# A change to a kernel

A Trainium2 kernel in Tile for eight cores. Each change is traced through the code before it is run; then its result is given, and at the end why.

## The inputs

From the reference program:

~~~python
D_MODEL = 1024
BATCH = 1
SEQ = 2048
DEPTH = 1
D_MIX = D_MODEL
D_A = D_MIX // 2
D_B = D_MIX - D_A
CHUNK = 128
H_A = 4
HD_A = D_A // H_A
H_B = 4
HD_B = D_B // H_B
CONV_W = 31
D_FF = 4 * D_MODEL
IN_COLS = 2 * D_A + 2 * D_B
EPS = 1e-6
kernel_name = "hybrid_sgu_conformer_conv_block"
_drawn_inputs = setup_float32
def setup_float32(seed: int = 0) -> dict:
    key = jax.random.key(0)
    ks = jax.random.split(key, 20)
    f32 = jnp.float32
    nrm = lambda k, shape, scale: jax.random.normal(k, shape, f32) * scale
    return {
        "x": jax.random.normal(ks[0], (BATCH, SEQ, D_MODEL), f32),
        "norm1_g": 1.0 + nrm(ks[1], (DEPTH, D_MODEL), 0.05),
        "w_in": nrm(ks[2], (DEPTH, D_MODEL, IN_COLS), D_MODEL ** -0.5),
        "sgu_ln_g": 1.0 + nrm(ks[3], (DEPTH, D_A), 0.05),
        "sgu_ln_b": nrm(ks[4], (DEPTH, D_A), 0.02),
        "sgu_w": nrm(ks[5], (DEPTH, H_A, CHUNK, CHUNK), CHUNK ** -0.5),
        "sgu_b": 1.0 + nrm(ks[6], (DEPTH, H_A, CHUNK), 0.1),
        "conv_w": nrm(ks[7], (DEPTH, CONV_W, D_B), CONV_W ** -0.5),
        "conv_b": nrm(ks[8], (DEPTH, D_B), 0.02),
        "conv_ln_g": 1.0 + nrm(ks[9], (DEPTH, D_B), 0.05),
        "conv_ln_b": nrm(ks[10], (DEPTH, D_B), 0.02),
        "w_out": nrm(ks[11], (DEPTH, D_MIX, D_MODEL), D_MIX ** -0.5),
        "norm2_g": 1.0 + nrm(ks[12], (DEPTH, D_MODEL), 0.05),
        "w_ff1": nrm(ks[13], (DEPTH, D_MODEL, D_FF), D_MODEL ** -0.5),
        "w_ff2": nrm(ks[14], (DEPTH, D_FF, D_MODEL), D_FF ** -0.5),
        "final_g": 1.0 + nrm(ks[15], (D_MODEL,), 0.05),
    }
def setup_float32(seed=0):
    import zlib
    import numpy as np
    out = dict(_drawn_inputs(seed))
    spreads = {}
    factors = {'sgu_ln_g': 4.247,
     'sgu_ln_b': 24.792,
     'conv_b': 4.045,
     'conv_ln_b': 7.055,
     'conv_ln_g': 3.636,
     'sgu_b': 2.922}
    for name, (base, spread) in spreads.items():
        noise = np.random.default_rng([zlib.crc32(name.encode()), seed]).standard_normal(out[name].shape)
        drawn = base * np.exp(spread * noise) if base else spread * noise
        out[name] = __import__('jax').numpy.asarray(drawn.astype(out[name].dtype))
    for name, factor in factors.items():
        out[name] = (out[name] * factor).astype(out[name].dtype)
    return out
def setup_inputs():
    return {k: jnp.asarray(v).astype(jnp.bfloat16) for k, v in setup_float32(0).items()}
~~~

## The kernel

This version passes the check below.

~~~python
import numpy as np
from concourse import bass, mybir
from concourse.libnrt import PhysicalAddress, get_dma_mask_from_physical, logical_to_physical_core_id
BF = mybir.dt.bfloat16
F32 = mybir.dt.float32
ACT = mybir.ActivationFunctionType
ALU = mybir.AluOpType
PE = mybir.EngineType.PE
ORDERED = {mybir.EngineType.PE, mybir.EngineType.Activation, mybir.EngineType.DVE}
EPS = 1e-6
TOK = 256
HALO = 32
SPANS = (("A", 0, 128, 1), ("B", 128, 64, 2), ("C", 192, 32, 4), ("D", 224, 32, 4))
NT = TOK + HALO
def input_shard_spec():
    return {}
def kernel(tc, ins, outs):
    nc = tc.nc
    out = outs[0]
    pid = nc.partition_id()
    prev = (pid + 7) % 8
    eye = np.eye(128, dtype=np.float32)
    tabA_np = np.concatenate([eye, np.triu(np.ones((128, 128), dtype=np.float32))], axis=1)
    S_np = np.zeros((128, 4, 128), dtype=np.float32)
    for i in range(4):
        for p in range(128):
            S_np[p, i, :] = -0.5 / 128
            S_np[p, i, 32 * i + p % 32] += 0.5
    I32_np = np.tile(np.eye(32, dtype=np.float32), (4, 1))
    tabB_np = np.concatenate([S_np.reshape(128, 512), I32_np], axis=1)
    pair_np = np.concatenate([np.tile(np.eye(64, dtype=np.float32), (2, 2)), np.tile(np.eye(32, dtype=np.float32), (4, 4))], axis=1) / 1024.0
    mask_np = np.ones((8, 128), dtype=np.float32)
    mask_np[0] = 0.0
    tabA_d = nc.inline_tensor(tabA_np, name="c_tabA")
    tabB_d = nc.inline_tensor(tabB_np, name="c_tabB")
    pair_d = nc.inline_tensor(pair_np, name="c_pair")
    mask_d = nc.inline_tensor(mask_np, name="c_mask")
    xr = ins["x"][0]
    with (
        tc.sbuf_pool(name="const", bufs=1) as cp,
        tc.sbuf_pool(name="w", bufs=11) as wp,
        tc.sbuf_pool(name="act", bufs=1) as ap,
        tc.sbuf_pool(name="tmp", bufs=2) as tp,
        tc.psum_pool(name="ps", bufs=8) as pp,
        tc.manual_schedule(engines=ORDERED),
    ):
        def psum(shape, dtype, name):
            return pp.tile(shape, dtype, name=name, tag="ps")
        xt = ap.tile([128, 2, 1024], BF, name="xt")
        xh = ap.tile([HALO, 1024], BF, name="xh")
        for t in range(2):
            nc.sync.dma_start(out=xt[:, t, :], in_=xr[bass.ds(pid * TOK + t * 128, 128), :])
        nc.sync.dma_start(out=xh[:], in_=xr[bass.ds(prev * TOK + (TOK - HALO), HALO), :])
        tabA = cp.tile([128, 256], BF, name="tabA")
        nc.gpsimd.dma_start(out=tabA[:], in_=tabA_d[:, :])
        ident = tabA[:, 0:128]
        tril = tabA[:, 128:256]
        vecs = ap.tile([32, 128], BF, name="vecs")
        vrow = {"norm1_g": 0, "norm2_g": 8}
        def load_vec(eng, nme, n):
            eng.dma_start(out=vecs[vrow[nme]:vrow[nme] + n, :], in_=ins[nme].rearrange("o (k p) -> (o k) p", p=128))
        load_vec(nc.scalar, "norm1_g", 8)
        cwr = ap.tile([124, 128], BF, name="cwr")
        nc.scalar.dma_start(out=cwr[:], in_=ins["conv_w"].rearrange("o k (c p) -> (o k c) p", p=128))
        load_vec(nc.scalar, "norm2_g", 8)
        hmask = cp.tile([HALO, 1], F32, name="hmask")
        nc.gpsimd.dma_start(out=hmask[:], in_=mask_d[bass.ds(pid, 1), 0:HALO].rearrange("o p -> p o"))
        tabB = cp.tile([128, 544], BF, name="tabB")
        nc.gpsimd.dma_start(out=tabB[:], in_=tabB_d[:, :])
        hvec = ap.tile([16, 128], BF, name="hvec")
        sgw = ap.tile([128, 4, 128], BF, name="sgw")
        sgb = ap.tile([1, 4, 128], BF, name="sgb")
        lng = cp.tile([128, 512], BF, name="lng")
        lnb = cp.tile([128, 512], BF, name="lnb")
        fgB = cp.tile([128, 1024], BF, name="fgB")
        fgq = {"A": fgB, "B": cp.tile([128, 512], BF, name="fg2"), "C": cp.tile([128, 256], BF, name="fg4")}
        fgq["D"] = fgq["C"]
        pairm = cp.tile([128, 256], F32, name="pairm")
        for i, nme in enumerate(("conv_b", "conv_ln_g", "conv_ln_b")):
            nc.gpsimd.dma_start(out=hvec[4 * i:4 * i + 4, :], in_=ins[nme].rearrange("o (k p) -> (o k) p", p=128))
        nc.gpsimd.dma_start(out=sgw[:], in_=ins["sgu_w"].rearrange("o h t s -> t (o h) s"))
        win_r = ins["w_in"].rearrange("o (k p) c -> p (o k) c", p=128)
        W = {}
        for nme in ("gate", "val", "v", "u"):
            W[nme] = wp.tile([128, 8, 512], BF, name="w_" + nme, tag="w")
        for nme, c0, h in (("gate", 1536, 0), ("val", 1024, 0), ("gate", 1536, 1), ("val", 1024, 1), ("v", 512, 0), ("v", 512, 1), ("u", 0, 0), ("u", 0, 1)):
            nc.sync.dma_start(out=W[nme][:, :, h * 256:(h + 1) * 256], in_=win_r[:, :, c0 + h * 256:c0 + (h + 1) * 256])
        wout_r = ins["w_out"].rearrange("o (k p) c -> p (o k) c", p=128)
        wo = []
        for n in range(2):
            wt = wp.tile([128, 8, 512], BF, name=f"wo{n}", tag="w")
            nc.sync.dma_start(out=wt[:], in_=wout_r[:, :, n * 512:(n + 1) * 512])
            wo.append(wt)
        w1_r = ins["w_ff1"].rearrange("o (k p) c -> p (o k) c", p=128)
        w1 = []
        for n in range(8):
            wt = wp.tile([128, 8, 512], BF, name=f"w1_{n}", tag="w")
            nc.sync.dma_start(out=wt[:], in_=w1_r[:, :, n * 512:(n + 1) * 512])
            w1.append(wt)
        w2_r = ins["w_ff2"].rearrange("o (k p) c -> p (o k) c", p=128)
        w2 = []
        for n in range(8):
            wt = wp.tile([128, 4, 1024], BF, name=f"w2_{n}", tag="w")
            nc.sync.dma_start(out=wt[:], in_=w2_r[:, n * 4:(n + 1) * 4, :])
            w2.append(wt)
        V, A, G, T = nc.vector, nc.scalar, nc.gpsimd, nc.tensor
        warm = cp.tile([128, 256], BF, name="warm")
        V.memset(warm[:], 0.0)
        ones1 = cp.tile([1, 128], BF, name="ones1")
        V.memset(ones1[:], 1.0)
        onesb = cp.tile([128, 128], BF, name="onesb")
        V.memset(onesb[:], 1.0)
        onesc = cp.tile([128, 1], BF, name="onesc")
        V.memset(onesc[:], 1.0 / 128)
        mhalf = cp.tile([128, 4], F32, name="mhalf")
        V.memset(mhalf[:], -0.5)
        epsc = cp.tile([128, 1], F32, name="epsc")
        V.memset(epsc[:], EPS)
        pwm = psum([128, 256], F32, "pwm")
        def busy(n):
            for _ in range(n):
                T.matmul(pwm[:], warm[:, 0:128], warm[:], start=True, stop=True)
        A.preload_act_table_set("sqrt_and_others")
        busy(25)
        junk = ap.tile([128, 1024], BF, name="junk")
        junk2 = ap.tile([128, 1024], BF, name="junk2")
        ss = cp.tile([128, 8], F32, name="ss")
        rr = cp.tile([128, 4], F32, name="rr")
        dr = ap.tile([128, 2, 128], BF, name="dr")
        drh = ap.tile([HALO, HALO], BF, name="drh")
        vc = cp.tile([128, 16], F32, name="vc")
        g1c = vc[:, 0:8]
        g2c = vc[:, 8:16]
        cwT = cp.tile([128, 31, 4], BF, name="cwT")
        def stats(src, P, i):
            A.activation(junk[:P, 0:512], src[:, 0:512], ACT.Square, accum_out=ss[:P, 2 * i:2 * i + 1])
            V.scalar_tensor_tensor(junk2[:P, 0:512], src[:, 512:1024], 1.0, src[:, 512:1024], ALU.mult, ALU.mult, accum_out=ss[:P, 2 * i + 1:2 * i + 2])
            V.tensor_scalar(ss[:P, 2 * i + 1:2 * i + 2], ss[:P, 2 * i + 1:2 * i + 2], 1.0 / 1024, EPS, ALU.mult, ALU.add)
            A.activation(rr[:P, i:i + 1], ss[:P, 2 * i:2 * i + 1], ACT.Sqrt, scale=1.0 / 1024, bias=ss[:P, 2 * i + 1:2 * i + 2])
        hT = ap.tile([128, 8, NT], BF, name="hT")
        pv = psum([128, 32], BF, "pv")
        T.transpose(pv[:, :16], vecs[:16, :], ident[:16, :16])
        V.tensor_copy(vc[:], pv[:, :16])
        pt = {}
        for t in range(2):
            for h in range(2):
                pt[t, h] = psum([128, 4, 128], F32, f"pt{t}{h}")
        def xT(t):
            for h in range(2):
                for kk in range(4):
                    k = 4 * h + kk
                    T.matmul(pt[t, h][:, kk, :], xt[:, t, k * 128:(k + 1) * 128], dr[:, t, :], start=True, stop=True)
        def hT_out(t):
            cs = slice(HALO + t * 128, HALO + (t + 1) * 128)
            for kk in (0, 2):
                V.tensor_tensor(hT[:, kk:kk + 2, cs], pt[t, 0][:, kk:kk + 2, :], g1c[:, kk:kk + 2].unsqueeze(2).broadcast_to([128, 2, 128]), ALU.mult)
            for kk in range(4):
                A.activation(hT[:, 4 + kk, cs], pt[t, 1][:, kk, :], ACT.Copy, scale=g1c[:, 4 + kk:5 + kk])
        for t in range(2):
            stats(xt[:, t, :], 128, t)
            V.reciprocal(rr[:, t:t + 1], rr[:, t:t + 1])
            V.tensor_scalar(dr[:, t, :], ident, rr[:, t:t + 1], None, ALU.mult)
            xT(t)
            busy(8)
        stats(xh[:], HALO, 2)
        V.reciprocal(rr[:HALO, 2:3], rr[:HALO, 2:3])
        V.tensor_scalar(drh[:], ident[:HALO, :HALO], rr[:HALO, 2:3], hmask[:], ALU.mult, ALU.mult)
        ph = psum([128, 8, HALO], F32, "ph")
        for k in range(8):
            T.matmul(ph[:, k, :], xh[:, k * 128:(k + 1) * 128], drh[:], start=True, stop=True)
        busy(8)
        hT_out(0)
        V.tensor_tensor(hT[:, :, 0:HALO], ph[:], g1c.unsqueeze(2).broadcast_to([128, 8, HALO]), ALU.mult)
        hT_out(1)
        pcw = psum([128, 124], BF, "pcw")
        T.transpose(pcw[:], cwr[:], ident[:124, :124])
        V.tensor_copy(cwT[:].rearrange("p k c -> p (k c)"), pcw[:])
        A.preload_act_table_set("gelu_and_others")
        I32 = tabB[:, 512:544]
        dgt = ap.tile([128, 4, 31, 32], BF, name="dgt", tag="e1")
        def build_dg(eng, c):
            eng.tensor_tensor(dgt[:, c], I32.unsqueeze(1).broadcast_to([128, 31, 32]),
                              cwT[:, :, c:c + 1].broadcast_to([128, 31, 32]), ALU.mult)
        build_dg(V, 0)
        build_dg(G, 2)
        build_dg(G, 3)
        G.dma_start(out=sgb[:], in_=ins["sgu_b"][:, :, :])
        G.dma_start(out=lng[:], in_=ins["sgu_ln_g"][:, :].broadcast_to([128, 512]))
        G.dma_start(out=lnb[:], in_=ins["sgu_ln_b"][:, :].broadcast_to([128, 512]))
        fg = ins["final_g"][:].unsqueeze(0)
        G.dma_start(out=fgB[:], in_=fg.broadcast_to([128, 1024]))
        for pc_, g_ in (("B", 2), ("C", 4)):
            q_, w_ = 128 // g_, 1024 // g_
            for n in range(g_):
                G.dma_start(out=fgq[pc_][q_ * n:q_ * n + q_, :], in_=fg[:, n * w_:(n + 1) * w_].broadcast_to([q_, w_]))
        G.dma_start(out=pairm[:], in_=pair_d[:, :])
        g = ap.tile([128, 4, NT], BF, name="g")
        pbuf = ap.tile([128, 2, 4, 512], BF, name="pbuf", tag="e0")
        vn = ap.tile([128, 2, 512], BF, name="vn")
        mixT = ap.tile([128, 8, TOK], BF, name="mixT")
        u = ap.tile([128, 4, TOK], BF, name="u")
        def gate_val(c):
            pg = psum([128, NT], F32, "pg")
            for k in range(8):
                T.matmul(pg[:], W["gate"][:, k, c * 128:(c + 1) * 128], hT[:, k, :], start=k == 0, stop=k == 7)
            th = tp.tile([128, NT], BF, name="th")
            A.activation(th[:], pg[:], ACT.Tanh, scale=0.5)
            pvl = psum([128, NT], F32, "pvl")
            for k in range(8):
                T.matmul(pvl[:], W["val"][:, k, c * 128:(c + 1) * 128], hT[:, k, :], start=k == 0, stop=k == 7)
            V.scalar_tensor_tensor(g[:, c, :], th[:], 1.0, pvl[:], ALU.add, ALU.mult)
        banks = {}
        def conv(c):
            p, c2 = divmod(c, 2)
            if c2 == 0:
                banks[p] = [psum([128, 2, TOK], F32, f"cv{i}") for i in range(4)]
            for q in range(8):
                for j in range(4):
                    k = 4 * q + j
                    if k > 30:
                        continue
                    for i in range(4):
                        r = slice(32 * i, 32 * i + 32)
                        T.matmul(banks[p][i][32 * j:32 * j + 32, c2, :], dgt[r, c, k, :], g[r, c, k + 2:k + 2 + TOK],
                                 start=q == 0, stop=(q == 7 or k == 27), tile_position=(32 * i, 32 * j))
        def conv_out(p):
            for i in range(4):
                src = banks[p][i][:].rearrange("p c t -> p (c t)")
                if i % 2 == 0:
                    A.copy(pbuf[:, p, i, :], src)
                else:
                    V.tensor_copy(pbuf[:, p, i, :], src)
        pvv = {}
        def vproj(t, ks):
            if 0 in ks:
                pvv[t] = psum([128, 512], F32, "pvv")
            for k in ks:
                T.matmul(pvv[t][:], hT[:, k, HALO + t * 128:HALO + (t + 1) * 128], W["v"][:, k, :], start=k == 0, stop=k == 7)
        def v_norm(t):
            gv = tp.tile([128, 512], F32, name="gv", tag="t2k", bufs=6)
            A.activation(gv[:], pvv[t][:], ACT.Gelu)
            st = tp.tile([128, 6], F32, name="st")
            mv = tp.tile([128, 2], F32, name="mv")
            rs = tp.tile([128, 1], F32, name="rs")
            V.bn_stats(st[:], gv[:])
            V.bn_aggr(mv[:], st[:])
            V.tensor_scalar(rs[:], mv[:, 1:2], EPS, None, ALU.add)
            G.tensor_tensor(rs[:], rs[:], mhalf[:, 0:1], ALU.pow)
            vtmp = tp.tile([128, 512], F32, name="vtmp", tag="t2k", bufs=6)
            V.scalar_tensor_tensor(vtmp[:], gv[:], mv[:, 0:1], lng[:], ALU.subtract, ALU.mult)
            V.scalar_tensor_tensor(vn[:, t, :], vtmp[:], rs[:], lnb[:], ALU.mult, ALU.add)
        pu = {}
        def uproj(c):
            c2 = c % 2
            if c2 == 0:
                pu[c // 2] = psum([128, 2, TOK], F32, "pu")
            for k in range(8):
                T.matmul(pu[c // 2][:, c2, :], W["u"][:, k, c * 128:(c + 1) * 128], hT[:, k, HALO:], start=k == 0, stop=k == 7)
            if c2 == 1:
                A.activation(u[:, c - 1:c + 1, :], pu[c // 2][:], ACT.Gelu)
        def mix(c):
            pm = psum([128, 2, TOK], F32, "pm")
            for c2 in range(2):
                for t in range(2):
                    o = pm[:, c2, t * 128:(t + 1) * 128]
                    T.matmul(o, vn[:, t, (c + c2) * 128:(c + c2 + 1) * 128], wT[:, c + c2, :], start=True, stop=False)
                    T.matmul(o, ones1[:], sgb[:, c + c2, :], start=False, stop=True)
            V.tensor_tensor(mixT[:, c:c + 2, :], u[:, c:c + 2, :], pm[:], ALU.mult)
        ccs, sqs, rs4s, dgr = {}, {}, {}, {}
        def combine(p):
            pc = psum([128, 2, 256], F32, "pc")
            for i in range(4):
                T.matmul(pc[:], tabB[:, i * 128:(i + 1) * 128], pbuf[:, p, i, :], start=i == 0, stop=i == 3)
            cc = tp.tile([128, 2, 256], F32, name="cc", tag="t2k", bufs=6)
            sq = tp.tile([128, 2, 256], BF, name="sq")
            for c2 in range(2):
                A.activation(sq[:, c2, :], pc[:, c2, :], ACT.Square, bias=cbc[:, 2 * p + c2:2 * p + c2 + 1])
            V.tensor_tensor(cc[:], pc[:], cbc[:, 2 * p:2 * p + 2].unsqueeze(2).broadcast_to([128, 2, 256]), ALU.add)
            ccs[p], sqs[p] = cc, sq
        def var(p):
            pvr = psum([128, 4], F32, "pvr")
            sqf = sqs[p][:].rearrange("p c t -> p (c t)")
            for m in range(4):
                T.matmul(pvr[:, m:m + 1], sqf[:, m * 128:(m + 1) * 128], onesc[:], start=True, stop=True)
            vs = tp.tile([128, 4], F32, name="vs")
            V.tensor_scalar(vs[:], pvr[:], EPS, None, ALU.add)
            rs4s[p] = tp.tile([128, 4], F32, name="rs4")
            G.tensor_tensor(rs4s[p][:], vs[:], mhalf[:], ALU.pow)
        def diag(p):
            dgr[p] = tp.tile([128, 4, 128], BF, name="d4")
            for m in range(4):
                V.tensor_scalar(dgr[p][:, m, :], ident, rs4s[p][:, m:m + 1], None, ALU.mult)
        def bcast(p):
            prb = psum([128, 512], F32, "prb")
            T.matmul(prb[:], onesb[:], dgr[p][:].rearrange("p m t -> p (m t)"), start=True, stop=True)
            z = tp.tile([128, 512], F32, name="z", tag="t2k", bufs=6)
            V.tensor_tensor(z[:], ccs[p][:].rearrange("p c t -> p (c t)"), prb[:], ALU.mult)
            for c2 in range(2):
                c = 2 * p + c2
                A.activation(mixT[:, 4 + c, :], z[:, c2 * 256:(c2 + 1) * 256], ACT.Silu, scale=hc[:, 4 + c:5 + c], bias=hc[:, 8 + c:9 + c])
        po = {}
        def wout(t, n, ks):
            if 0 in ks:
                po[t, n] = psum([128, 512], F32, f"po{t}{n}")
            for k in ks:
                T.matmul(po[t, n][:], mixT[:, k, t * 128:(t + 1) * 128], wo[n][:, k, :], start=k == 0, stop=k == 7)
        gate_val(0)
        build_dg(V, 1)
        gate_val(1)
        ph2 = psum([128, 16], BF, "ph2")
        T.transpose(ph2[:, 0:12], hvec[:12, :], ident[:12, :12])
        hc = cp.tile([128, 16], F32, name="hc")
        V.tensor_copy(hc[:, :12], ph2[:, :12])
        cb2 = cp.tile([128, 4], BF, name="cb2")
        V.tensor_scalar(cb2[:], ph2[:, 0:4], 2.0, None, ALU.mult)
        cen = cp.tile([128, 128], BF, name="cen")
        V.tensor_scalar(cen[:], ident, 0.5, -0.5 / 128, ALU.mult, ALU.add)
        conv(0)
        wT = cp.tile([128, 4, 128], BF, name="wT")
        pw = psum([128, 4, 128], BF, "pw")
        for h in range(4):
            T.transpose(pw[:, h, :], sgw[:, h, :], ident)
        V.tensor_tensor(wT[:], pw[:], tril.unsqueeze(1).broadcast_to([128, 4, 128]), ALU.mult)
        pcb = psum([128, 4], F32, "pcb")
        T.matmul(pcb[:], cen[:], cb2[:], start=True, stop=True)
        cbc = cp.tile([128, 4], F32, name="cbc")
        V.tensor_copy(cbc[:], pcb[:])
        gate_val(2)
        vproj(0, range(0, 4))
        conv(1)
        conv_out(0)
        gate_val(3)
        vproj(0, range(4, 8))
        v_norm(0)
        conv(2)
        vproj(1, range(0, 8))
        v_norm(1)
        uproj(0)
        conv(3)
        conv_out(1)
        uproj(1)
        combine(0)
        uproj(2)
        var(0)
        uproj(3)
        combine(1)
        diag(0)
        mix(0)
        var(1)
        bcast(0)
        mix(2)
        wout(0, 0, range(0, 4))
        diag(1)
        wout(0, 1, range(0, 4))
        bcast(1)
        wout(1, 0, range(0, 4))
        wout(1, 1, range(0, 4))
        x2 = ap.tile([128, 2, 1024], BF, name="x2")
        h2 = ap.tile([128, 8, TOK], BF, name="h2")
        f = ap.tile([128, 32, TOK], BF, name="f")
        def x2_half(t, n):
            sl = slice(n * 512, (n + 1) * 512)
            V.tensor_tensor(x2[:, t, sl], po[t, n][:], xt[:, t, sl], ALU.add)
        def h2_half(t, n):
            pt2 = psum([128, 4, 128], BF, "pt2")
            for kk in range(4):
                T.transpose(pt2[:, kk, :], x2[:, t, (4 * n + kk) * 128:(4 * n + kk + 1) * 128], ident)
            cs = slice(t * 128, (t + 1) * 128)
            if t == 0:
                for kk in range(4):
                    A.activation(h2[:, 4 * n + kk, cs], pt2[:, kk, :], ACT.Copy, scale=g2c[:, 4 * n + kk:4 * n + kk + 1])
            else:
                V.tensor_tensor(h2[:, 4 * n:4 * n + 4, cs], pt2[:], g2c[:, 4 * n:4 * n + 4].unsqueeze(2).broadcast_to([128, 4, 128]), ALU.mult)
        def ff1(pf, j2, j, ts):
            for k in range(8):
                T.matmul(pf[:, j2, ts], w1[j // 4][:, k, (j % 4) * 128:(j % 4 + 1) * 128], h2[:, k, ts], start=k == 0, stop=k == 7)
        def ff1_out(pf, j):
            rl = tp.tile([128, 2, TOK], F32, name="rl", tag="t2k", bufs=6)
            A.activation(rl[:], pf[:], ACT.Relu)
            V.tensor_tensor(f[:, j:j + 2, :], rl[:], rl[:], ALU.mult)
        wout(0, 0, range(4, 8))
        x2_half(0, 0)
        wout(0, 1, range(4, 8))
        x2_half(0, 1)
        h2_half(0, 0)
        wout(1, 0, range(4, 8))
        x2_half(1, 0)
        h2_half(0, 1)
        wout(1, 1, range(4, 8))
        x2_half(1, 1)
        h2_half(1, 0)
        pfs = [psum([128, 2, TOK], F32, "pf") for _ in range(2)]
        for j in range(2):
            ff1(pfs[0], j, j, slice(0, 128))
        h2_half(1, 1)
        for j in range(2):
            ff1(pfs[1], j, j + 2, slice(0, 128))
        for j in range(4):
            ff1(pfs[j // 2], j % 2, j, slice(128, 256))
            if j % 2:
                ff1_out(pfs[j // 2], j - 1)
        r2 = cp.tile([128, 2], F32, name="r2")
        ss2 = cp.tile([128, 2], F32, name="ss2")
        for t in range(2):
            A.activation(junk[:], x2[:, t, :], ACT.Square, accum_out=ss2[:, t:t + 1])
            V.tensor_scalar(r2[:, t:t + 1], ss2[:, t:t + 1], 1.0 / 1024, EPS, ALU.mult, ALU.add)
            V.reciprocal(r2[:, t:t + 1], r2[:, t:t + 1])
        x2q, r2q = {"A": x2[:, 0, :]}, {"A": r2[:, 0:1]}
        for nme, t0, q_, g_ in SPANS[1:]:
            w_ = 1024 // g_
            x2q[nme] = ap.tile([128, w_], BF, name="x2q" + nme)
            r2q[nme] = cp.tile([128, 1], F32, name="r2q" + nme)
            for n in range(g_):
                G.dma_start(out=x2q[nme][q_ * n:q_ * n + q_, :], in_=x2[t0 - 128:t0 - 128 + q_, 1, n * w_:(n + 1) * w_])
                G.dma_start(out=r2q[nme][q_ * n:q_ * n + q_, :], in_=r2[t0 - 128:t0 - 128 + q_, 1:2])
        for j in range(4, 32, 2):
            pf = psum([128, 2, TOK], F32, "pf")
            for j2 in range(2):
                ff1(pf, j2, j + j2, slice(0, 256))
            ff1_out(pf, j)
        ss3 = cp.tile([128, 4], F32, name="ss3")
        r3 = cp.tile([128, 4], F32, name="r3")
        evA = ap.tile([128, 8, 1024], BF, name="evA")
        evB = ap.tile([128, 8, 512], BF, name="evB", tag="e0")
        evC = ap.tile([128, 2, 8, 256], BF, name="evC", tag="e1")
        ev = {"A": evA[:], "B": evB[:], "C": evC[:, 0], "D": evC[:, 1]}
        G.memset(evA[:], 0.0)
        G.memset(evB[:], 0.0)
        G.memset(evC[:], 0.0)
        y, x3 = {}, {}
        for nme, t0, q_, g_ in SPANS:
            w_ = 1024 // g_
            if nme == "A":
                y[nme] = ap.tile([128, w_], BF, name="yA", tag="junk2")
                x3[nme] = ap.tile([128, w_], F32, name="x3A")
            else:
                y[nme] = tp.tile([128, w_], BF, name="y" + nme, tag="d4" if nme == "D" else "sq")
                x3[nme] = tp.tile([128, w_], F32, name="x3" + nme, tag="t2k", bufs=6)
        dst = out.rearrange("o (r t) d -> t (o r) d", r=8)
        def norm_sq(i):
            nme = SPANS[i][0]
            A.activation(junk[:, :x3[nme].shape[1]], x3[nme][:], ACT.Square, accum_out=ss3[:, i:i + 1])
        def norm_out(i):
            nme, t0, q_, g_ = SPANS[i]
            if g_ > 1:
                pss = psum([128, 1], F32, "pss")
                T.matmul(pss[:], pairm[:, 0:128] if g_ == 2 else pairm[:, 128:256], ss3[:, i:i + 1], start=True, stop=True)
                A.activation(r3[:, i:i + 1], pss[:], ACT.Sqrt, bias=epsc[:])
            else:
                A.activation(r3[:, i:i + 1], ss3[:, i:i + 1], ACT.Sqrt, scale=1.0 / 1024, bias=epsc[:])
            V.reciprocal(r3[:, i:i + 1], r3[:, i:i + 1])
            V.scalar_tensor_tensor(y[nme][:], x3[nme][:], r3[:, i:i + 1], fgq[nme][:], ALU.mult, ALU.mult)
        pb = {}
        def ff2_piece(i, ks):
            nme, t0, q_, g_ = SPANS[i]
            w_ = 1024 // g_
            if 0 in ks:
                pb[i] = psum([128, w_], F32, "pb")
            for k in ks:
                for n in range(g_):
                    T.matmul(pb[i][q_ * n:q_ * n + q_, :], f[:, k, t0:t0 + q_], w2[k // 4][:, k % 4, n * w_:(n + 1) * w_],
                             start=k == 0, stop=k == 31, tile_position=(0, q_ * n))
        def piece_x3(i):
            nme = SPANS[i][0]
            V.scalar_tensor_tensor(x3[nme][:], pb[i][:], r2q[nme][:], x2q[nme][:], ALU.mult, ALU.add)
        pa = [psum([128, 512], F32, f"pa{n}") for n in range(2)]
        for n in range(2):
            sl = slice(n * 512, (n + 1) * 512)
            for k in range(32):
                T.matmul(pa[n][:], f[:, k, 0:128], w2[k // 4][:, k % 4, sl], start=k == 0, stop=k == 31)
            V.scalar_tensor_tensor(x3["A"][:, sl], pa[n][:], r2[:, 0:1], x2[:, 0, sl], ALU.mult, ALU.add)
        norm_sq(0)
        norm_out(0)
        for i in range(1, 4):
            ff2_piece(i, range(0, 16))
            if i > 1:
                norm_out(i - 1)
            ff2_piece(i, range(16, 32))
            piece_x3(i)
            norm_sq(i)
        norm_out(3)
        order = "ABCD"
        with tc.collective(replica_groups=[list(range(8))], shared_outs=[evA[:], evB[:], evC[:]], sems=4) as cc_:
            for arm in tc.SwitchCoreId([mybir.EngineType.Pool]):
                rank = arm.logical % 8
                phys = [logical_to_physical_core_id(arm.logical - rank + r, arm.node_id_4) for r in range(8)]
                to = PhysicalAddress.from_phys(phys[0])
                masks = [get_dma_mask_from_physical(p, phys[0]) for p in phys]
                for i, nme in enumerate(order):
                    cc_.remote_dma(ev[nme][:, rank, :], y[nme][:], remote_sem=cc_.sems[i], pid=to.pnc, routing_id=to.rid, dma_engine_mask=masks[rank])
                if rank == 0:
                    for i, nme in enumerate(order):
                        cc_.wait_inc(cc_.sems[i], sum(bin(m).count("1") for m in masks), acquire=[ev[nme]])
            for i, (nme, t0, q_, g_) in enumerate(SPANS):
                w_ = 1024 // g_
                for n in range(g_):
                    eng = nc.scalar if n % 2 else nc.sync
                    eng.dma_start(out=dst[t0:t0 + q_, :, n * w_:(n + 1) * w_], in_=ev[nme][q_ * n:q_ * n + q_, :, :])
~~~

## The check

Each version is built for the chip and then run in the instruction-level simulator with its race detector on. The run must end, and the outputs must be finite and agree with the reference within bounds. A version can fail by a data race, a semaphore race, a deadlock, NaN or inf, wrong values, a read of memory that it has not written, or a refusal by the build. The simulator fills memory that was never written with NaN and refuses most reads of bytes that still belong to an earlier tile. Tile gives a tile its slot at its first write; tiles of one tag take their slots in the order in which the code first writes them, while other ready work may be reordered; a deadlock over slots is found when the kernel is built.

## Change 1, to the kernel above

~~~diff
--- before.py
+++ after.py
@@ -424,9 +424,6 @@
         evB = ap.tile([128, 8, 512], BF, name="evB", tag="e0")
         evC = ap.tile([128, 2, 8, 256], BF, name="evC", tag="e1")
         ev = {"A": evA[:], "B": evB[:], "C": evC[:, 0], "D": evC[:, 1]}
-        G.memset(evA[:], 0.0)
-        G.memset(evB[:], 0.0)
-        G.memset(evC[:], 0.0)
         y, x3 = {}, {}
         for nme, t0, q_, g_ in SPANS:
             w_ = 1024 // g_
~~~

### Trace

1. The diff has one hunk. It deletes `G.memset(evA[:], 0.0)`, `G.memset(evB[:], 0.0)` and `G.memset(evC[:], 0.0)`. The buffers are `evA` (bf16 [128, 8, 1024], 16 KiB per partition, its own tag), `evB` (8 KiB, tag `e0`, shared with `pbuf`) and `evC` (8 KiB, tag `e1`, shared with `dgt`), in pool `ap` with `bufs=1`. No PSUM bank, shape or index changes.

2. Who else writes these tiles? The only remaining writer is `cc_.remote_dma(ev[nme][:, rank, :], y[nme][:], ...)`. Its target core is `to = PhysicalAddress.from_phys(phys[0])`, which does not depend on `rank`. Rank 0 sends to itself; ranks 3 and 7 send their blocks to rank 0 as well. Within the destination, `rank` picks only the block in the middle dimension.

3. Coverage on rank 0: eight senders, r = 0 to 7, write `ev["A"][:, r, :]`, each 128 partitions by 1024. B fills [128, 8, 512]. C fills `evC[:, 0]` and D fills `evC[:, 1]`, each [128, 8, 256]. Every element of the three tiles on rank 0 receives data, so zeros are not needed there for the values.

4. Does rank 0 read after the data lands? `if rank == 0:` runs `cc_.wait_inc(cc_.sems[i], sum(...), acquire=[ev[nme]])` for each of four semaphores. The sum counts the mask bits of all eight senders. The Trainium skill's DMA page says that only the full completion count shows that all data has landed. The sum and the masks are untouched, so the rank 0 reads remain ordered.

5. Coverage on ranks 1 to 7: no remote DMA has one of them as its target. Take rank 3. Its arm issues four sends whose destination address is on rank 0, and it skips the wait. In its own SBUF, `evA`, `evB` and `evC` receive no byte at all from the collective. Before the change, the three memsets were the writers on these cores.

6. Do those ranks read the tiles? The store loop `for i, (nme, t0, q_, g_) in enumerate(SPANS):` is indented under the `with`, not under the `for arm` loop or `if rank == 0`. All eight cores run `eng.dma_start(out=dst[...], in_=ev[nme][q_ * n:q_ * n + q_, :, :])`. First trip: A, n = 0, partitions 0 to 127, all eight blocks of `evA`. Middle trip: B, n = 1, partitions 64 to 127 of `evB`. Last trip: D, n = 3, partitions 96 to 127 of `evC[:, 1]`. On ranks 1 to 7 each is a read with no preceding write.

7. What do these bytes hold? `evA` has a tag of its own, so on those cores it is memory that was never written under that tile. `evB` sits in the `e0` slot, last filled by `conv_out` through `pbuf[:, p, i, :]`. `evC` sits in the `e1` slot, last filled by `build_dg` through `dgt[:, c]`. On ranks 1 to 7 the latter two still hold the earlier tiles' data, which the simulator refuses to read; the first holds the NaN fill.

8. Could `shared_outs=[evA[:], evB[:], evC[:]]` count as a write on each core? Its implementation is not printed. At build time `shared_outs` names the local tiles, so a slot may be given and the build need not object. That bookkeeping puts no bytes into rank 3's SBUF. Whether opening a collective over unwritten tiles is refused cannot be seen.

9. Does losing the memsets also open a race on rank 0? A peer's data for B could arrive while rank 0 still reads `pbuf` in `combine(1)`. The memset was the local write that waited for `pbuf`'s release. Now the first local write is the collective's own, and the peers' readiness would have to follow that release through `shared_outs`; the printed lines neither show nor exclude it. In time, `combine(1)` lies before all of ff1 and ff2, while the first sends need a finished `y["A"]`, so an actual collision is remote.

10. Slots: `pbuf`'s last reader is `combine(1)` and `dgt`'s is `conv(3)`, both far before the collective. A later first write for `evB` and `evC` makes no cycle. Pool instructions only become fewer, and no wait was attached to the memsets by hand.

11. Weighing: rank 0's result would be complete and right. On seven cores the final stores read `evA`, `evB` and `evC` with no writer, on every schedule. The forecast is a refused read of unwritten or foreign bytes. NaN in those cores' outputs is the near alternative; a build refusal over `shared_outs` is less likely. A pass would need the other ranks' stores to go unexamined.

Verdict before the run: it reads memory that it has not written, or goes out of bounds (chance of passing: 10 in 100).

### Result

The version read memory that it had not written, or went out of bounds.

~~~text
concourse.bass_interp.WorkerFailure: Worker process crashed during simulation: 5 (exit code 1)
Worker 5 raised RuntimeError: Attempt to read data for sbuf tensor evB_1590 (id: 126) accessed memory that's potentially conflicting with
- pbuf_350 (line 198, id: 61)
~~~

## Trying a fix

Steps 5 to 7 found this fault. Worker 5 is one of the ranks without incoming data; its final store read evB_1590 (id 126) in the e0 bytes still owned by pbuf_350 (id 61, line 198). Rank 0 alone receives, so only its arm should store; that covers evA and evC too.

~~~diff
--- before.py
+++ after.py
@@ -489,7 +489,6 @@
                     for i, nme in enumerate(order):
                         cc_.wait_inc(cc_.sems[i], sum(bin(m).count("1") for m in masks), acquire=[ev[nme]])
-            for i, (nme, t0, q_, g_) in enumerate(SPANS):
-                w_ = 1024 // g_
-                for n in range(g_):
-                    eng = nc.scalar if n % 2 else nc.sync
-                    eng.dma_start(out=dst[t0:t0 + q_, :, n * w_:(n + 1) * w_], in_=ev[nme][q_ * n:q_ * n + q_, :, :])
+                    for i, (nme, t0, q_, g_) in enumerate(SPANS):
+                        w_ = 1024 // g_
+                        for n in range(g_):
+                            G.dma_start(out=dst[t0:t0 + q_, :, n * w_:(n + 1) * w_], in_=ev[nme][q_ * n:q_ * n + q_, :, :])
~~~

Rank 0 stores blocks that all eight senders fill, after each announced count; the other ranks read none of the three tiles, so the deleted memsets stay deleted. The stores use Pool because the switch names only Pool. The risks are that the check also wants a written output on ranks 1 to 7, which formerly stored zeros, and that the collective's opening fails to wait for the release of pbuf and dgt. A pass is somewhat more likely than not. Chance of passing: 62 in 100.

The patched version passed the check.

The run confirms that the build and the simulator accept the stores inside rank 0's arm, and that the check passes without stores on ranks 1 to 7; the patched version was not run on a chip. The patch cures the fault and keeps all three deletions. It gives up those ranks' output writes and the split of the stores between `nc.sync` and `nc.scalar`; all now issue from Pool. The move to Pool was not tested alone.

## Why change 1 failed

The rule that decides the case is the check's own: the simulator refuses most reads of bytes that still belong to an earlier tile, and the final store's read of `evB` is one of them. Before the change, the three `G.memset` lines were the local writes ahead of the final stores on every core. On ranks 1 to 7 they supplied defined zeros, not a result.

On a chip (not run) the seven cores would store stale bytes where the kernel before the change stores zeros, and rank 0's blocks would still be complete. By that reading only the checker objects.

The trace in hindsight. Steps 5 to 7 decided it: no sender targets ranks 1 to 7, yet all eight store.

Step 5, "it skips the wait", is false: `wait_inc` only declares a count, and the join pads the other arms, so stores after it wait for the largest count. That brings no data.

Step 7, "the latter two still hold the earlier tiles' data", is too wide: `dgt` fills 4·31·32·2 = 7936 of `evC`'s 8192 bytes, leaving 256 outside it; `evB` is covered fully.

The result settles step 8's doubt: the build accepted unwritten `shared_outs`. Step 9's race over `pbuf` rested on unprinted collective ordering. The patched version also has no local write to `evB` before the sends, and the race detector reported nothing there, which makes an ordering through the collective likely.

To carry over. When an initialising write of a collective's destination is removed, check on every rank, not just the one that receives, which write precedes each read of it, inside an arm or after the join, and whose slot the tile shares.
